# A change to a kernel

A Trainium2 kernel in raw Bass. Each change is traced through the code before it is run; then its result is given, and at the end why.

## The inputs

From the reference program:

~~~python
D_MODEL = 1024
BATCH = 1
SEQ = 1024
DEPTH = 1
GRID_W = 64
HEAD_DIM = 64
RW_HEADS = 4
RW_WIDTH = RW_HEADS * HEAD_DIM
RW_DECAY_RANK = 32
RW_ICLR_RANK = 32
RW_GATE_RANK = 64
RW_GN_EPS = 64e-5
NA_HEADS = 4
NA_WIDTH = NA_HEADS * HEAD_DIM
NA_WIN_ROWS = 8
NA_WIN_COLS = 16
MLA_HEADS = 8
MLA_Q_RANK = 256
MLA_KV_RANK = 128
MLA_NOPE_DIM = 64
MLA_ROPE_DIM = 32
MLA_V_DIM = 64
MLA_WIDTH = MLA_HEADS * MLA_V_DIM
ROPE_THETA = 10000.0
Q_BLOCK = 128
MIX_WIDTH = RW_WIDTH + NA_WIDTH + MLA_WIDTH
RW_IN = 3 * RW_WIDTH + 2 * RW_DECAY_RANK + 2 * RW_ICLR_RANK + RW_GATE_RANK
NA_IN = 3 * NA_WIDTH
MLA_IN = MLA_Q_RANK + MLA_KV_RANK + MLA_ROPE_DIM
IN_WIDTH = RW_IN + NA_IN + MLA_IN
D_FF = -(-8 * D_MODEL // (3 * 256)) * 256
DN_ALPHA = (2 * DEPTH) ** 0.25
DN_BETA = (8 * DEPTH) ** -0.25
LN_EPS = 1e-5
RMS_EPS = 1e-6
NEG_INF = -1e30
kernel_name = "hybrid_rwkv7_natten2d_mla_encoder"
~~~

The reference program's inputs, by name, type and shape:

~~~text
x: float32 [1, 1024, 1024]
ln_in_g: float32 [1024]
ln_in_b: float32 [1024]
w_in: float32 [1, 1024, 2144]
rw_mu: float32 [1, 2, 960]
rw_w0: float32 [1, 2, 256]
rw_w2: float32 [1, 2, 32, 256]
rw_a0: float32 [1, 2, 256]
rw_a2: float32 [1, 2, 32, 256]
rw_g2: float32 [1, 64, 256]
rw_k_k: float32 [1, 256]
rw_k_a: float32 [1, 256]
rw_r_k: float32 [1, 4, 64]
rw_gn_g: float32 [1, 256]
rw_gn_b: float32 [1, 256]
na_rpb: float32 [1, 4, 15, 31]
mla_q_norm_g: float32 [1, 256]
mla_w_q_b: float32 [1, 256, 768]
mla_kv_norm_g: float32 [1, 128]
mla_w_kv_b: float32 [1, 128, 1024]
w_out: float32 [1, 1024, 1024]
ln1_g: float32 [1, 1024]
ln1_b: float32 [1, 1024]
w_ffn_gate: float32 [1, 1024, 2816]
w_ffn_up: float32 [1, 1024, 2816]
w_ffn_down: float32 [1, 2816, 1024]
ln2_g: float32 [1, 1024]
ln2_b: float32 [1, 1024]
~~~

## The kernel

This version passes the check below. Parts that the changes do not touch are left out, as marked.

~~~python
from contextlib import ExitStack
import concourse.bass as bass
from concourse import mybir
F32 = mybir.dt.float32
F32R = mybir.dt.float32r
ALU = mybir.AluOpType
ACT = mybir.ActivationFunctionType
AX = mybir.AxisListType
ds = bass.ds
P = 128
T = 1024
D = 1024
NT = T // P
KT = D // P
HALF = 512
# ... lines 16 to 18 left out
LN_EPS, RMS_EPS, GN_EPS = 1e-5, 1e-6, 64e-5
ALPHA = 2 ** 0.25
DECAY_SCALE = 0.6065306597126334
M_R, M_K, M_V, M_LORA, M_GATE, M_NQ, M_NK, M_CQ, M_CKV = 0, 2, 4, 6, 7, 8, 10, 12, 14
NM = 15
NSHIFT = 8
PW = T + 2
LEVELS = 5
C_ID, C_HEADS, C_ONES, C_REC_F, C_REC_B, C_BEFORE_F, C_BEFORE_B, C_LV = 0, 1, 2, 3, 4, 5, 6, 7
# ... lines 28 to 31 left out
PARAMS = {}
def _params():
    at = 0
# ... lines 35 to 102 left out
        elif kind in TOGETHER:
            banks[job] = (4 + turn[0], 6 + turn[1])
            turn = [1 - turn[0], 1 - turn[1]]
        elif kind in LEVEL_JOBS:
            banks[job] = (4 + 2 * d + turn[d],)
            turn[d] = 1 - turn[d]
        elif kind in ("A", "KR", "R"):
# ... lines 110 to 115 left out
    last, before = {}, {}
    for job in PLAN:
        before[job] = sorted({last[b] for b in banks[job] if b in last})
# ... lines 119 to 123 left out
        self.eng, self.sem, self.base, self.n = eng, sem, 0, 0
    def add(self, ins):
        ins.then_inc(self.sem, 1)
        self.n += 1
    def wait(self):
        self.eng.wait_ge(self.sem, self.base + self.n)
# ... lines 130 to 135 left out
def hybrid_encoder(nc, a, out):
    with ExitStack() as ctx:
        def sb(name, cols, dt=F32):
            return ctx.enter_context(nc.sbuf_tensor(name, [P, cols], dt))
        def sem(name):
            return ctx.enter_context(nc.semaphore(name))
# ... lines 142 to 149 left out
        arena = sb("arena", guard_at + 2 * T + 896)
        X0, MIX0, PR0 = 0, 8192, 16384
        HT0 = (PR0 + NM * PW + 7) // 8 * 8
        VN0 = HT0 + 8192
        WK0 = VN0 + 2048
        def reg(at, cols):
            return arena[:, at:at + cols]
        def rounded(name, at, cols):
            return nc.alloc_sbuf_tensor_at(name, [P, cols], F32R, offset=arena_at + 4 * at)[:, :]
        def cst(c, n=1):
            return consts[:, c * P:(c + n) * P]
        def pcol(name, i=0, rows=slice(0, P)):
            at, n = PARAMS[name]
            assert i < n
            return par[rows, at + i:at + i + 1]
# ... lines 165 to 168 left out
        v_na = reg(VN0, 2048).rearrange("p (t c) -> p t c", t=NT)
        NSLOT = 2
# ... lines 171 to 173 left out
        h_hi = [rounded(f"h_hi{k}", HT0 + 1024 * k, 1024) for k in range(KT)]
        h_lo = [rounded(f"h_lo{k}", MIX0 + 1024 * k, 1024) for k in range(KT)]
# ... lines 176 to 178 left out
        wv_parts = [rounded(f"wv_parts{n}", at, 1024) for n, at in
                    enumerate((WK0 + 1024, WK0 + 2048, guard_at, WK0))]
        def wv_part(n, part):
            return wv_parts[n].rearrange("p (k s c) -> p k s c", k=2, s=2)[:, :, part, :]
# ... lines 183 to 191 left out
        NU = 32
# ... lines 193 to 195 left out
        rope_sb = reg(HT0, T)
        q_hi = [rounded(f"q_hi{b}", HT0 + 2048 + 1024 * b, T) for b in range(2)]
        k_hi = [rounded(f"k_hi{b}", HT0 + 4096 + 1024 * b, T) for b in range(2)]
        q_lo = [rounded(f"q_lo{b}", (guard_at + 1152, VN0 + 128)[b], T) for b in range(2)]
        k_lo = [rounded(f"k_lo{b}", (guard_at + 128, HT0 + 1024)[b], T) for b in range(2)]
        q_raw = [reg((guard_at + 1152, VN0 + 128)[b], T) for b in range(2)]
        k_raw = reg(guard_at + 128, T)
        vh = [reg(HT0 + 6144 + 1024 * b, 1024).rearrange("p (t c) -> p t c", t=NT) for b in range(2)]
        NE = 3
        e_ring = [reg(WK0 + 128 + 1024 * j, T) for j in range(NE)]
        w_q = [reg(guard_at + 2 * T + 128 + 256 * b, 256).rearrange("p (k c) -> p k c", k=2) for b in range(2)]
        w_kv = [reg(guard_at + 2 * T + 640 + P * b, P) for b in range(2)]
        max_row = reg(HT0, 2 * P).rearrange("p (b c) -> p b c", b=2)
        inv_sum = reg(VN0 + 1152, T)
        last_sums = reg(guard_at + 128, T)
        g_max = stats[:, 136:152].rearrange("p (b c) -> p b c", b=2)
        HEADS = 8
        MLA_SCALE = 96 ** -0.5
        def tok(m):
            return proj[:, m, 1:1 + T]
        def halves(ap):
            return ap.rearrange("p (h c) -> p h c", h=NH)
        sh = reg(X0, 8192).rearrange("p (m t) -> p m t", m=NSHIFT)
        r_sh, k_sh, v_sh2, lora_sh, gate_sh = sh[:, 0:2], sh[:, 2:4], sh[:, 4:6], sh[:, 6], sh[:, 7]
        prod = reg(PR0, 16384).rearrange("p (s q t) -> p s q t", s=4, q=4)
        Rt, Kt, Bt, At = (prod[:, j] for j in range(4))
        gate_o = reg(PR0 + 16384, 2048).rearrange("p (h t) -> p h t", h=2)
        bonus = reg(PR0 + 18432, 2048).rearrange("p (h t) -> p h t", h=2)
        ST0 = PR0 + 20480
# ... lines 225 to 231 stand in the diff
        sfac = stats[:, 184:216].rearrange("p (q c) -> p q c", q=4)
        one_less_ka = stats[:, 216:218]
        middle = stats[:, 256:288].rearrange("p (q c) -> p q c", q=4)
# ... lines 235 to 238 left out
        at = [ST0, ST0 + 10240]
        free = [(X0, 4096), (X0 + 6144, 2048)]
        def small(cols):
            if at[0] + cols <= at[1]:
                at[0] += cols
                return reg(at[0] - cols, cols)
            at[0], n = free.pop(0)
            at[1] = at[0] + n
            return small(cols)
        def heads4(cols=P):
# ... lines 249 to 258 left out
        at[:] = free.pop(0)
        at[1] += at[0]
# ... lines 261 to 263 left out
        at[:] = free.pop(0)
        at[1] += at[0]
        Us = [pairs2() for d in range(2)]
        G6 = [heads4(64) for d in range(2)]
        def at_chunk(d, i):
            j = i if d == 0 else NT - 1 - i
            return slice(P * j, P * j + P)
        def keys(tile, d, hp, i, e):
            return tile[64 * e:64 * e + 64, 2 * d + hp, at_chunk(d, i)]
        def quads(d, p):
            even, odd = slice(64 * p, 64 * p + 32), slice(64 * p + 32, 64 * p + 64)
            return (even, odd) if d == 0 else (odd, even)
        def halves_of(d):
            low, high = slice(0, 64), slice(64, 128)
# ... lines 278 to 280 left out
        own_block = cst(C_BLOCK).rearrange("p (k c) -> p k c", c=32).unsqueeze(1).to_broadcast([P, 4, 4, 32])
# ... lines 282 to 290 left out
        W_OUT_AT = (44 * 1024, 45 * 1024, guard_at + 1792, 16 * 1024, 17 * 1024, 18 * 1024, 19 * 1024, 46 * 1024)
        W_OUT_EARLY = (3, 4, 5, 6)
        def w_out_half(k, hf):
            at = W_OUT_AT[k] + HALF * (1 - hf if k in (5, 6) else hf)
# ... lines 295 to 327 left out
        left_ring = [[rounded(f"left{n}_{part}", 1024 * (28 + n) + HALF * j, HALF) for j, part in enumerate(("hi", "lo"))]
                     for n in range(NSLOTS)]
        right_ring = [[rounded(f"right{n}_{part}", 1024 * (16 + 2 * n + j), 1024) for j, part in enumerate(("hi", "lo"))]
                      for n in range(2)]
        left_last = [[rounded_part(f"left_last{f}_{part}", act_place(f, n), HALF, HALF) for n, part in enumerate(("hi", "lo"))]
# ... lines 333 to 339 left out
        def right_part(p, part):
            phase, f, w = p
            if phase == 3:
                return right_last[f][part]
            n = 1 - w if phase == 1 else w
            return right_ring[(HF * phase + f) % 2][part][:, HALF * n:HALF * n + HALF]
# ... lines 346 to 354 left out
        psum = ctx.enter_context(nc.psum_tensor("psum", [P, 8, HALF], F32))
        def bank(b, cols=HALF, rows=slice(0, P)):
            return psum[rows, b, 0:cols]
# ... lines 358 to 373 left out
        ln_tr, h_tmp_ready, h_hi_ready, h_lo_ready = sem("ln_tr"), [sem("h_tmp_a"), sem("h_tmp_v")], sem("h_hi_ready"), sem("h_lo_ready")
        resid_ready, spilled = sem("resid_ready"), sem("spilled")
        weights_in = [sem(f"weights_in{s}") for s in range(4)]
# ... lines 377 to 383 stand in the diff
                                                            sem("na_max_ready"), sem("na_e_ready"))
        na_inv_ready, na_tr, na_et_ready, na_pv, na_o_ready, na_ot, na_mixed = (sem("na_inv_ready"), sem("na_tr"), sem("na_et_ready"), sem("na_pv"),
                                                                  sem("na_o_ready"), sem("na_ot"), sem("na_mixed"))
        rope_in, sq_ready, ms_done, ms_ready, ms_sd, lat_ready = (sem("rope_in"), sem("sq_ready"), sem("ms_done"),
                                                                  sem("ms_ready"), sem("ms_sd"), sem("lat_ready"))
# ... lines 389 to 398 left out
        lora_in, shift_done, lora_act, nrm_sq, nrm_done, nrm_sd, kk_ready, z_done, z_sig = (
            sem("lora_in"), sem("shift_done"), sem("lora_act"), sem("nrm_sq"), sem("nrm_done"), sem("nrm_sd"),
            sem("kk_ready"), sem("z_done"), sem("z_sig"))
# ... lines 402 to 441 left out
        def gate_loaded(eng, f):
            eng.wait_ge(weights_in[f % 2], 16 * (NM // 2 + (f + 1) % 2) + 16 * (f // 2 + 1))
# ... lines 444 to 459 left out
        def _(sp):
# ... lines 461 to 467 left out
            sp.dma_start(wv_raw, a["w_nv"]).then_inc(wv_in, 16)
# ... lines 469 to 472 left out
            sp.wait_ge(p_lo_ready, NM - 2)
            sp.dma_start(w_raw[0], a["w_in"][NM - 1]).then_inc(weights_in[0], 16)
            sp.wait_ge(wv_lo_ready, 4)
            sp.dma_start(lora_w, a["lora"][:, 0:8, :]).then_inc(lora_in, 16)
            sp.wait_ge(vproj_done, NT)
# ... lines 478 to 481 left out
            sp.wait_ge(na_pv, NU)
# ... lines 483 to 497 left out
            sp.dma_start(gate_w, a["lora"][:, 8:10, :]).then_inc(lora_in, 16)
# ... lines 499 to 520 left out
            def put_out(f):
                sp.wait_ge(ff_ready, count_at(2, f, 1))
                sp.wait_ge(first_sums, f // 2 + 1)
                sp.dma_start(act_dram[:, T * f:T * f + T], part_of(ACT_PLACES[f % KEPT], 0, T)).then_inc(act_out, 16)
# ... lines 525 to 545 left out
            def bring_back(f):
                sp.dma_start(reg(1024 * BACK_PLACES[f], T), act_dram[:, T * f:T * f + T]).then_inc(rows_in_place[f // 4], 16)
# ... lines 548 to 599 left out
        def _(pool):
# ... lines 601 to 604 left out
            pool.memset(proj[:, 0:NSHIFT, 0:1], 0.0).then_inc(pads, 1)
            pool.memset(proj[:, 0:NSHIFT, T + 1:T + 2], 0.0).then_inc(pads, 1)
# ... lines 607 to 615 left out
            pool.wait_ge(vproj_done, NT)
            own.add(pool.memset(q_diag[:, :, :], 0.0))
            own.wait()
            pool.wait_ge(evac_a, NM + NSLOT)
            pool.wait_ge(evac_v, NM + NSLOT)
            for n in range(NU):
# ... lines 622 to 624 left out
                for e in range(2):
                    rows = slice(64 * e, 64 * e + 64)
                    pool.tensor_copy(q_diag[rows, n % 2, 64 * e:64 * e + 64],
                                     proj[rows, M_NQ + hp, 1 + 64 * row:1 + 64 * row + 64]).then_inc(q_diag_ready, 1)
            pool.wait_ge(q_diag_ready, 2 * NU)
            pool.wait_ge(na_ot, NU)
            for b in range(2):
                pool.memset(vh[b][:, :, 64:128], 1.0).then_inc(v_ones, 1)
                pool.wait_ge(v_ones, 2 * b + 1)
# ... lines 634 to 640 stand in the diff
                own.add(pool.tensor_tensor(Bt[:, q], Kt[:, q], kk[:, hp], ALU.mult))
                own.wait()
                own.add(pool.tensor_scalar(Bt[:, q], Bt[:, q], -1.0, None, ALU.mult))
                own.add(pool.tensor_scalar(Kt[:, q], Kt[:, q], pcol("k_a", hp), one_less_ka[:, hp:hp + 1],
                                           ALU.mult, ALU.add))
                own.wait()
                own.add(pool.tensor_tensor(Kt[:, q], Kt[:, q], k_sh[:, hp], ALU.mult))
# ... lines 648 to 654 left out
            def level(d, m, i):
# ... lines 656 to 660 left out
                pool.tensor_tensor(Lev[d][m % 2], Araw[i % 2][d], four_heads(cst((C_LV if d == 0 else C_LVT) + m - 1)),
# ... lines 662 to 671 left out
            def own_blocks(full, compact, which, i):
                for d in range(2):
                    pool.wait_ge(xt_ready, XTC_AT[d, 4, i])
                    rows64 = halves_of(d)[which]
                    for at in (rows64.start, rows64.start + 32):
                        rows = slice(at, at + 32)
# ... lines 678 to 699 left out
        def _(act):
            def sd_in(hf):
                act.wait_ge(var_ready, hf + 1)
                act.activation(sd[:, 4 * hf:4 * hf + 4], mv[:, 4 * hf:4 * hf + 4, 1], ACT.Sqrt).then_inc(sd_ready, 1)
            def p_hi(j):
                act.wait_ge(weights_in[j % 2], 16 * (j // 2) + 16)
                act.activation(w_parts[j % 2][0], w_raw[j % 2], ACT.Copy).then_inc(p_hi_ready, 1)
            def wv_hi(n):
                act.activation(wv_part(n, 0), wv_raw[:, 2 * n:2 * n + 2, :], ACT.Copy).then_inc(wv_hi_ready, 1)
            for hf in range(2):
# ... lines 710 to 713 left out
                def copy_even(k):
# ... lines 715 to 717 left out
                    act.activation(h_tmp[k % 4], bank(4 + k % 4 if hf else k), ACT.Identity,
                                   bias=pcol("ln_in_b", k), scale=pcol("ln_in_g", k)).then_inc(h_tmp_ready[0], 1)
                copy_even(0)
                for k in range(KT):
                    act.wait_ge(h_tmp_ready[k % 2], 4 * hf + k // 2 + 1)
                    act.activation(h_hi[k][:, hf * HALF:(hf + 1) * HALF], h_tmp[k % 4], ACT.Copy).then_inc(h_hi_ready, 1)
# ... lines 724 to 727 left out
            act.sem_inc(evac_a, NSLOT)
            for j in range(NM):
                act.wait_ge(proj_done, j + 1 + NSLOT)
# ... lines 731 to 766 stand in the diff
                    act.wait_ge(na_max_ready, n + 1)
                    if n >= 2:
                        act.wait_ge(na_tr, n - 1)
# ... lines 770 to 773 left out
                if 2 <= n <= NU + 1:
# ... lines 775 to 778 left out
                    act.activation(na_et[:, u % 2], bank(2 + u % 2), ACT.Copy).then_inc(na_et_ready, 1)
                if 4 <= n <= NU + 3:
# ... lines 781 to 786 left out
                    for e in range(2):
                        rows = slice(64 * e, 64 * e + 64)
                        act.activation(na_o[rows, b], psum[rows, 4 + b, 64 * e:64 * e + 64], ACT.Copy,
                                       scale=na_inv[rows, u % 8:u % 8 + 1]).then_inc(na_o_ready, 1)
                if n >= 5:
# ... lines 792 to 794 left out
                    for e in range(2):
                        act.activation(mix[64 * e:64 * e + 64, 2 + hp, 64 * row:64 * row + 64],
                                       psum[0:64, 6 + b, 64 * e:64 * e + 64], ACT.Copy).then_inc(na_mixed, 1)
            def copy_queries(i, b):
                act.wait_ge(pr_q, 2 * i + (b + 1))
                act.activation(halves(q_hi[b][0:64, :]), psum[0:64, 0:2, :], ACT.Copy).then_inc(q_nope, 1)
            def copy_keys(i, b):
                act.wait_ge(pr_k, 2 * i + (b + 1))
                act.activation(halves(k_hi[b][0:64, :]), psum[0:64, 2:4, :], ACT.Copy).then_inc(k_nope, 1)
                act.wait_ge(pr_v, 2 * i + (b + 1))
                act.activation(vh[b][:, :, 0:64], psum[:, 4:6, :].rearrange("p h (t c) -> p (h t) c", c=P)[:, :, 64:128],
                               ACT.Copy).then_inc(v_ready, 1)
                act.wait_ge(q_rope, 2 * i + (b + 1))
                act.activation(q_hi[b][64:96, :], q_raw[b][64:96, :], ACT.Copy).then_inc(q_rounded, 1)
            def copy_max(i, b):
                act.wait_ge(mt_done, 2 * i + (b + 1))
                act.activation(max_row[0:NT, b, :], psum[0:NT, 4, 0:P], ACT.Copy).then_inc(mt_copied, 1)
                act.wait_ge(max_in[b], 16 * i + 16)
                act.activation(q_hi[b][96:97, :], q_raw[b][96:97, :], ACT.Copy).then_inc(max_ready, 1)
            def decays(q):
# ... lines 815 to 818 left out
                def exp(dst, src, sign):
                    act.activation(dst, src, ACT.Exp, scale=sign * DECAY_SCALE).then_inc(ex_ready, 1)
# ... lines 821 to 829 left out
            def head_exps(i, b, ahead, ahead2, with_decays=False, last=False):
                for kt in range(NT):
# ... lines 832 to 836 left out
                    act.activation(halves(e_ring[kt % NE]), psum[:, 2 * (kt % 2):2 * (kt % 2) + 2, :], ACT.Exp,
                                   scale=MLA_SCALE).then_inc(e_ready, 1)
# ... lines 839 to 845 left out
                act.activation(halves((last_sums if last else inv_sum)[64 * b:64 * b + 64, :]), psum[64:128, 6:8, :],
                               ACT.Copy).then_inc(sums_copied, 1)
# ... lines 848 to 862 left out
            for hp in range(2):
                act.wait_ge(gate_done, hp + 1)
                act.activation(halves(gate_o[:, hp]), psum[:, 4 + 2 * hp:6 + 2 * hp, :], ACT.Copy).then_inc(gate_ready, 1)
# ... lines 866 to 894 left out
            for hp in range(2):
                act.wait_ge(gn_centred, hp + 1)
                act.activation(Bt[:, hp], At[:, hp], ACT.Square).then_inc(gn_sq, 1)
            for hp in range(2):
                act.wait_ge(gn_ms, hp + 1)
                act.activation(Bt[:, hp], Bt[:, hp], ACT.Sqrt).then_inc(gn_sd, 1)
            def part_to_hi(f, p):
# ... lines 902 to 910 left out
                at = 0 if p in (1, 5, 6) else HALF
                act.activation(part_ring[(FF_AT[f, p] - 1) % NPARTS][0], raw[:, at:at + HALF], ACT.Copy).then_inc(part_hi, 1)
            def sd1(hf):
                act.wait_ge(var_ready, NH + hf + 1)
                act.activation(sd[:, 4 * hf:4 * hf + 4], mv[:, 4 * hf:4 * hf + 4, 1], ACT.Sqrt).then_inc(sd_ready, 1)
            def turned(hf, n):
                k = (n + 4 * hf) % KT
                act.wait_ge(ln_tr, 2 * KT + 8 * hf + n + 1)
                if hf == 0:
                    act.activation(h_raw[0][:, HALF * k:HALF * k + HALF], bank(n % 4), ACT.Identity,
                                   bias=pcol("ln1_b", k), scale=pcol("ln1_g", k)).then_inc(h_tmp_ready[0], 1)
                else:
                    act.activation(h_raw[1][:, HALF * k:HALF * k + HALF], bank(TURN_BANKS[n % 4]), ACT.Identity,
                                   bias=pcol("ln1_b", k), scale=pcol("ln1_g", k)).then_inc(h_tmp_ready[0], 1)
            def turned_hi(hf, n):
# ... lines 926 to 928 left out
                act.activation(h_part[p][0][k % 4 // 2][:, HALF * (k % 2):HALF * (k % 2) + HALF], h_raw[hf][:, HALF * k:HALF * k + HALF],
                               ACT.Copy).then_inc(h_hi_ready, 1)
            def sum_hi(p, i):
# ... lines 932 to 936 left out
                act.activation(h_part[p][0][i], T_SUMS[p][:, 1024 * i:1024 * i + 1024], ACT.Copy).then_inc(h_hi_ready, 1)
# ... lines 938 to 1007 left out
            def left_hi(p):
# ... lines 1009 to 1019 left out
                act.activation(left_parts(p)[0], left_raw(p), ACT.Copy).then_inc(left_hi_ready, 1)
            def right_hi(step):
# ... lines 1022 to 1032 left out
                act.activation(right_parts(step)[0], right_raw(step), ACT.Copy).then_inc(right_hi_ready, 1)
# ... lines 1034 to 1063 left out
            for t in range(NT):
                act.wait_ge(means2, t + 1)
                act.activation(unused2, resid2[t], ACT.Square, bias=less_mean[:, t:t + 1],
                               accum_out=squares[:, t:t + 1]).then_inc(squares2, 1)
                act.wait_ge(squares2, t + 1)
                act.activation(sd[:, t:t + 1], squares[:, t:t + 1], ACT.Sqrt, bias=eps2, scale=1.0 / D).then_inc(sd_ready, 1)
        @block.vector
        def _(v):
            own = Chain(v, dve)
            def normalise_in(hf):
# ... lines 1074 to 1083 left out
                own.add(v.reciprocal(rs[:, 4 * hf:4 * hf + 4], sd[:, 4 * hf:4 * hf + 4]))
# ... lines 1085 to 1091 left out
            for hf in range(2):
# ... lines 1093 to 1096 left out
                for k in range(0, KT, 2):
                    v.wait_ge(ln_tr, 8 * hf + k + 2)
                    v.tensor_scalar(h_tmp[k % 4 + 1], bank(5 + k % 4 if hf else k + 1), pcol("ln_in_g", k + 1),
                                    pcol("ln_in_b", k + 1), ALU.mult, ALU.add).then_inc(h_tmp_ready[1], 1)
                    for j in range(k, k + 2):
                        v.wait_ge(h_hi_ready, 8 * hf + j + 1)
                        v.tensor_tensor(h_lo[j][:, hf * HALF:(hf + 1) * HALF], h_tmp[j % 4],
                                        h_hi[j][:, hf * HALF:(hf + 1) * HALF], ALU.subtract).then_inc(h_lo_ready, 1)
                if hf == 0:
                    p_lo(1)
            v.sem_inc(evac_v, NSLOT)
            keep_c = stats[:, 224:224 + NSHIFT]
            own.add(v.tensor_tensor(keep_c, par[:, PARAMS["mu0"][0]:PARAMS["mu0"][0] + NSHIFT],
                                    par[:, PARAMS["mu1"][0]:PARAMS["mu1"][0] + NSHIFT], ALU.add))
            own.wait()
            own.add(v.tensor_scalar(keep_c, keep_c, -1.0, 1.0, ALU.mult, ALU.add))
# ... lines 1113 to 1125 stand in the diff
                        v.wait_ge(spilled, 16)
                    v.wait_ge(evac_a, m + 1 + NSLOT)
                    v.wait_ge(evac_v, m + 1 + NSLOT)
                    own.add(v.tensor_scalar(sh[:, m], tok(m), keep_c[:, m:m + 1], None, ALU.mult))
                    own.wait()
                    own.add(v.scalar_tensor_tensor(out=sh[:, m], in0=proj[:, m, 0:T], scalar=pcol("mu0", m),
                                                   in1=sh[:, m], op0=ALU.mult, op1=ALU.add))
                    own.wait()
                    v.scalar_tensor_tensor(out=sh[:, m], in0=proj[:, m, 2:T + 2], scalar=pcol("mu1", m),
                                           in1=sh[:, m], op0=ALU.mult, op1=ALU.add).then_inc(shift_done, 1)
                if j == NM - 2:
                    for n in range(4):
# ... lines 1138 to 1147 stand in the diff
            v.wait_ge(bias_in, 16)
            v.wait_ge(const_in, 16)
            flat = na_bias.rearrange("p h r c -> p (h r) c")
            keep = cst(C_COLS)[:, 0:64].unsqueeze(1).to_broadcast([P, 2 * NDR, 64])
            fill = cst(C_COLS)[:, 64:128].unsqueeze(1).to_broadcast([P, 2 * NDR, 64])
            own.add(v.tensor_tensor(flat, flat, keep, ALU.mult))
# ... lines 1154 to 1186 stand in the diff
                    v.wait_ge(na_s_done, n + 1)
                    if n >= 2:
                        v.wait_ge(na_e_ready, n - 1)
                    v.scalar_tensor_tensor(out=na_s[:, b], in0=bank(b), scalar=0.125,
# ... lines 1191 to 1195 left out
                if n >= 3:
                    u = n - 3
                    v.wait_ge(na_e_ready, u + 1)
                    v.reciprocal(na_inv[:, u % 8:u % 8 + 1], na_sum[:, u % 8:u % 8 + 1]).then_inc(na_inv_ready, 1)
            v.wait_ge(rope_in, 16)
            v.tensor_tensor(k_raw[64:96, :], gate_sh[64:96], rope_sb[64:96, :], ALU.mult).then_inc(kpe_ready, 1)
            v.tensor_tensor(e_ring[0][64:96, :], gate_sh[96:128], rope_sb[96:128, :], ALU.mult).then_inc(kpe_ready, 1)
            v.wait_ge(kpe_ready, 2)
            v.tensor_tensor(k_raw[64:96, :], k_raw[64:96, :], e_ring[0][64:96, :], ALU.add).then_inc(kpe_ready, 1)
# ... lines 1205 to 1210 left out
            def head_parts(i, b, before=False):
                v.wait_ge(pr_q, 2 * i + (b + 1))
                turned = halves(q_raw[b][64:96, :])
                own.add(v.tensor_tensor(turned, psum[64:96, 0:2, :], halves(rope_sb[64:96, :]), ALU.mult))
                own.wait()
                own.add(v.tensor_tensor(psum[64:96, 0:2, :], psum[96:128, 0:2, :], halves(rope_sb[96:128, :]), ALU.mult))
# ... lines 1217 to 1219 left out
                v.tensor_tensor(halves(q_lo[b][0:64, :]), psum[0:64, 0:2, :], halves(q_hi[b][0:64, :]),
                                ALU.subtract).then_inc(q_split, 1)
                v.wait_ge(k_nope, 2 * i + (b + 1))
                v.tensor_tensor(halves(k_lo[b][0:64, :]), psum[0:64, 2:4, :], halves(k_hi[b][0:64, :]),
# ... lines 1224 to 1228 left out
            def sums(q):
                x = by_chunk(Rt[:, q])
                for c in range(NT):
                    own.add(v.tensor_tensor_scan(x[:, c], cst(C_ONES), x[:, c], 0.0, ALU.mult, ALU.add))
# ... lines 1233 to 1292 left out
            for q in range(4):
                hp = q % 2
                if q < 2:
                    v.tensor_tensor(by_chunk(At[:, q])[:, :, 0], by_chunk(kk[:, hp])[:, :, 0], lead[:, q],
                                    ALU.mult).then_inc(prods_ready, 1)
                    v.tensor_tensor(by_chunk(At[:, q])[:, :, 1:P], by_chunk(Rt[:, q])[:, :, 0:P - 1],
                                    by_chunk(kk[:, hp])[:, :, 1:P], ALU.mult).then_inc(prods_ready, 1)
                else:
                    v.tensor_tensor(At[:, q], Rt[:, q], kk[:, hp], ALU.mult).then_inc(prods_ready, 1)
# ... lines 1302 to 1395 left out
            for hp in range(2):
                v.wait_ge(gn_mean, hp + 1)
                v.scalar_tensor_tensor(out=halves(At[:, hp]), in0=psum[:, 2 * hp:2 * hp + 2, :], scalar=-1.0 / 64,
                                       in1=halves(y_out[:, hp]), op0=ALU.mult, op1=ALU.add).then_inc(gn_centred, 1)
# ... lines 1400 to 1440 left out
            def part(ap, i):
                return ap[:, 1024 * i:1024 * i + 1024]
            def sum5(i):
                v.wait_ge(h_tmp_ready[0], KT + 8)
                v.wait_ge(h_tmp_ready[1], KT + 8)
                v.tensor_tensor(part(b_first[1], i), part(b_first[1], i), part(b_first[0], i), ALU.subtract).then_inc(t_sums, 1)
            def sum6(i):
                v.wait_ge(t_sums, i + 1)
                v.wait_ge(h_lo_ready, 2 * KT + 12)
                v.tensor_tensor(part(b_second[1], i), part(b_second[1], i), part(b_first[1], i), ALU.subtract).then_inc(t_sums, 1)
            def sum7(i):
                v.wait_ge(t_sums, 2 + i + 1)
                v.tensor_tensor(part(b_first[0], i), part(b_second[1], i), part(b_first[0], i), ALU.subtract).then_inc(t_sums, 1)
            def sum4(i):
                v.tensor_tensor(part(b_second[0], i), part(b_second[0], i), part(b_second[1], i), ALU.subtract).then_inc(t_sums, 1)
            def sum_lo(p, i):
# ... lines 1457 to 1461 left out
                v.tensor_tensor(h_part[p][1][i], part(T_SUMS[p], i), h_part[p][0][i], ALU.subtract).then_inc(h_lo_ready, 1)
            def part_to_lo(f, p):
                raw = {1: raw_gate, 6: raw_gate, 2: raw_gate, 3: raw_gate, 7: raw_gate, 5: raw_up, 4: raw_up}[p][f % 2]
                at = 0 if p in (1, 5, 6) else HALF
                hi, lo = part_ring[(FF_AT[f, p] - 1) % NPARTS]
                v.wait_ge(part_hi, FF_AT[f, p])
                v.tensor_tensor(lo, raw[:, at:at + HALF], hi, ALU.subtract).then_inc(part_lo, 1)
# ... lines 1469 to 1758 left out
        def _(pe):
# ... lines 1760 to 1769 left out
            def first_project(b, hf):
                pe.wait_ge(p_lo_ready, b + 1)
                w_hi_b, w_lo_b = w_parts[b]
                for k in range(KT):
                    pe.wait_ge(h_lo_ready, 8 * hf + k + 1)
                    for n, (w, x) in enumerate(((w_hi_b, h_hi), (w_hi_b, h_lo), (w_lo_b, h_hi))):
# ... lines 1776 to 1778 left out
            pe.sem_inc(proj_done, NSLOT)
# ... lines 1780 to 1785 left out
            def project(b, i, j):
                pe.wait_ge(p_lo_ready, 2 * i + (j + 1))
                pe.wait_ge(evac_a, 2 * i + (j + 1))
                pe.wait_ge(evac_v, 2 * i + (j + 1))
                w_hi_b, w_lo_b = w_parts[b]
                for hf in range(NH):
                    cols = slice(hf * HALF, (hf + 1) * HALF)
                    for k in range(KT):
                        for n, (w, x) in enumerate(((w_hi_b, h_hi), (w_hi_b, h_lo), (w_lo_b, h_hi))):
                            mm = pe.matmul(bank(2 * b + hf), w[:, P * k:P * k + P], x[k][:, cols],
                                           start=(k == 0 and n == 0), stop=(k == KT - 1 and n == 2))
                mm.then_inc(proj_done, 1)
# ... lines 1798 to 1814 stand in the diff
                return mm
            def low_rank(j):
# ... lines 1817 to 1843 stand in the diff
                    row, hp, b = n // 2, n % 2, n % 2
                    first = window(row)[0]
                    pe.wait_ge(q_diag_ready, 2 * (n + 1))
# ... lines 1847 to 1850 left out
                if 2 <= n <= NU + 1:
# ... lines 1852 to 1858 left out
                if 3 <= n <= NU + 2:
# ... lines 1860 to 1862 left out
                    vals = v_sh if first % 2 else v_na
# ... lines 1864 to 1870 left out
                if n >= 5:
                    u = n - 5
                    pe.wait_ge(na_o_ready, 2 * (u + 1))
                    if u >= 2:
# ... lines 1875 to 1881 stand in the diff
                    for k in range(2):
                        mm = pe.matmul(bank(hf), w_q[b][:, k, :], tok(M_CQ + k)[:, hf * HALF:(hf + 1) * HALF],
                                       start=(k == 0), stop=(k == 1))
                mm.then_inc(pr_q, 1)
            def project_k(i, b):
                for hf in range(NH):
                    mm = pe.matmul(bank(2 + hf, rows=slice(0, 64)), w_kv[b][:, 0:64],
                                   tok(M_CKV)[:, hf * HALF:(hf + 1) * HALF], start=True, stop=True)
                mm.then_inc(pr_k, 1)
            def head_values(i, b):
                for t in range(NT):
                    mm = pe.matmul(psum[:, 4 + t // 4, t % 4 * P:t % 4 * P + P], tok(M_CKV)[:, t * P:(t + 1) * P],
# ... lines 1894 to 1909 left out
            def scores(i, b, kt, ahead):
# ... lines 1911 to 1918 left out
                keys_at = slice(kt * P, (kt + 1) * P)
                for n, (k_part, q_part, rows) in enumerate(((k_hi, q_hi, 97), (k_hi, q_lo, 96), (k_lo, q_hi, 96))):
# ... lines 1921 to 1974 left out
            pe.wait_ge(lora_in, 32)
            for hp in range(2):
                over_channels(4 + 2 * hp, gate_w[:, hp, :], gate_sh).then_inc(gate_done, 1)
            for hp in range(2):
                pe.wait_ge(rk_ready, hp + 1)
                pe.wait_ge(gate_ready, hp + 1)
                over_channels(4 + 2 * hp, cst(C_HEADS), bonus[:, hp]).then_inc(bonus_done, 1)
# ... lines 1982 to 2115 left out
            for hp in range(2):
                over_channels(2 * hp, cst(C_HEADS), y_out[:, hp]).then_inc(gn_mean, 1)
# ... lines 2118 to 2131 left out
            for hp in range(2):
                pe.wait_ge(gn_sq, hp + 1)
                over_channels(2 * hp, cst(C_HEADS), Bt[:, hp]).then_inc(gn_var, 1)
# ... lines 2135 to 2253 left out
    own = 32 * (row // 32) + np.arange(32)[None, :]
# ... lines 2255 to 2272 left out
def layout(x, ln_in_g, ln_in_b, w_in, rw_mu, rw_w0, rw_w2, rw_a0, rw_a2, rw_g2, rw_k_k, rw_k_a,
# ... lines 2274 to 2281 left out
    cols = list(range(0, 960)) + list(range(pe0, pe0 + 32)) + list(range(pe0 + 16, pe0 + 32)) + \
# ... lines 2283 to 2287 left out
    def put(name, v):
        at, n = PARAMS[name]
# ... lines 2290 to 2306 left out
        for hp in range(2):
            lora[2 * d + hp, 32 * d:32 * d + 32] = np.asarray(rw_w2)[0, d][:, hp * P:(hp + 1) * P]
            lora[4 + 2 * d + hp, 64 + 32 * d:96 + 32 * d] = np.asarray(rw_a2)[0, d][:, hp * P:(hp + 1) * P]
    for hp in range(2):
# ... lines 2311 to 2335 left out
~~~

## The check

Each version is built for the chip and then run in the instruction-level simulator with its race detector on. The run must end, and the outputs must be finite and agree with the reference within bounds. A version can fail by a data race, a semaphore race, a deadlock, NaN or inf, wrong values, a read of memory that it has not written, or a refusal by the build. The simulator fills memory that was never written with NaN and refuses most reads of bytes that still belong to an earlier tile.

## Change 1, to the kernel above

~~~diff
--- before.py
+++ after.py
@@ -225,7 +225,9 @@
         kk = reg(MIX0, 2048).rearrange("p (h t) -> p h t", h=2)
         half = lora_sh
         lora_w = reg(guard_at + 1024, 1024).rearrange("p (j c) -> p j c", j=8)
-        key_norm = [reg(MIX0 + 4096 + 1024 * b, T) for b in range(2)]
+        key_norm = [tok(m) for m in (M_LORA, M_GATE)]
+        lat_sq = [reg(WK0 + 3072, T), reg(WK0 + 4096, T), tok(M_V)]
+        V_BANKS = (2, 3, 0, 1)
         gate_w = reg(guard_at + 1152, 256).rearrange("p (j c) -> p j c", j=2)
         y_out = mix[:, 0:2]
         gfac = stats[:, 152:184].rearrange("p (q c) -> p q c", q=4)
@@ -377,7 +379,7 @@
         p_hi_ready, p_lo_ready, wv_hi_ready, wv_lo_ready = (sem("p_hi_ready"), sem("p_lo_ready"), sem("wv_hi_ready"),
                                                             sem("wv_lo_ready"))
         proj_done, evac_a, evac_v = sem("proj_done"), sem("evac_a"), sem("evac_v")
-        wv_in, vproj_done, v_evac, v_half, pads, shifted = (sem("wv_in"), sem("vproj_done"), sem("v_evac"), sem("v_half"), sem("pads"),
+        wv_in, vproj_done, v_evac, pads, shifted = (sem("wv_in"), sem("vproj_done"), sem("v_evac"), sem("pads"),
                                                     sem("shifted"))
         bias_in, q_diag_ready = sem("bias_in"), sem("q_diag_ready")
         na_s_done, na_s_biased, na_max_ready, na_e_ready = (sem("na_s_done"), sem("na_s_biased"),
@@ -634,7 +636,7 @@
                 pool.memset(k_hi[b][96:97, :].bitcast(F32), 1.0).then_inc(v_ones, 1)
                 pool.wait_ge(v_ones, 2 * b + 2)
             pool.wait_ge(z_sig, 8)
-            pool.wait_ge(kk_ready, 8)
+            pool.wait_ge(kk_ready, 2)
             pool.wait_ge(s_done, 1)
             for q in range(4):
                 hp = q % 2
@@ -731,36 +733,44 @@
                 act.activation(proj[:, j, 1:1 + HALF], bank(2 * (j % 2)), ACT.Copy).then_inc(evac_a, 1)
                 if j + 2 < NM:
                     p_hi(j + 2)
-                if j == NM - 2:
+                if j == 9:
+                    act.wait_ge(shift_done, 2)
+                    act.activation(lora_sh[0:64], lora_sh[0:64], ACT.Tanh).then_inc(lora_act, 1)
+                    act.activation(gate_sh[0:64], gate_sh[0:64], ACT.Sigmoid).then_inc(lora_act, 1)
+                elif j == 11:
+                    act.wait_ge(shift_done, 4)
+                    for hp in range(2):
+                        act.activation(key_norm[hp], k_sh[:, hp], ACT.Square, scale=pcol("k_k", hp)).then_inc(nrm_sq, 1)
+                elif j == NM - 2:
                     act.wait_ge(wv_in, 16)
                     act.wait_ge(p_lo_ready, NM)
                     for n in range(4):
                         if n == 2:
                             act.wait_ge(wv_lo_ready, 2)
                         wv_hi(n)
+                    for hp in range(2):
+                        act.wait_ge(nrm_done, hp + 1)
+                        act.activation(halves(key_norm[hp]), psum[:, 4 + 2 * hp:6 + 2 * hp, :], ACT.Sqrt).then_inc(nrm_sd, 1)
+            for j, m in enumerate((M_CQ, M_CQ + 1, M_CKV)):
+                act.wait_ge(evac_a, m + 1 + NSLOT)
+                act.wait_ge(evac_v, m + 1 + NSLOT)
+                if m == M_CKV:
+                    act.wait_ge(shift_done, NSHIFT)
+                act.activation(lat_sq[j], tok(m), ACT.Square).then_inc(sq_ready, 1)
             for t in range(NT):
                 act.wait_ge(vproj_done, t + 1)
-                act.activation(v_na[:, t, :], bank(t, 256), ACT.Copy).then_inc(v_half, 1)
-            act.wait_ge(shift_done, 2)
-            act.activation(lora_sh[0:64], lora_sh[0:64], ACT.Tanh).then_inc(lora_act, 1)
-            act.activation(gate_sh[0:64], gate_sh[0:64], ACT.Sigmoid).then_inc(lora_act, 1)
-            act.wait_ge(shift_done, NSHIFT)
-            for hp in range(2):
-                act.activation(key_norm[hp], k_sh[:, hp], ACT.Square, scale=pcol("k_k", hp)).then_inc(nrm_sq, 1)
-            act.wait_ge(evac_v, NM + NSLOT)
-            for j, m in enumerate((M_CQ, M_CQ + 1, M_CKV)):
-                act.activation(e_ring[j], tok(m), ACT.Square).then_inc(sq_ready, 1)
-            for hp in range(2):
-                act.wait_ge(nrm_done, hp + 1)
-                act.activation(halves(key_norm[hp]), psum[:, 2 * hp:2 * hp + 2, :], ACT.Sqrt).then_inc(nrm_sd, 1)
+                act.activation(v_na[:, t, :], bank(V_BANKS[t % 4], 256), ACT.Copy).then_inc(v_evac, 1)
+                if t == 4:
+                    for j in range(2):
+                        act.wait_ge(ms_ready, j + 1)
+                        act.activation(lat_sq[j], lat_sq[j], ACT.Sqrt).then_inc(ms_sd, 1)
             for j in range(8):
                 act.wait_ge(z_done, j + 1)
+                if j == 6:
+                    act.wait_ge(kk_ready, 2)
                 b = 2 * (j % 2) + 4
                 act.activation(halves((Rt if j < 4 else Kt)[:, j % 4]), psum[:, b:b + 2, :], ACT.Sigmoid,
                                bias=pcol("w0" if j < 4 else "a0", j % 4)).then_inc(z_sig, 1)
-            for j in range(2):
-                act.wait_ge(ms_ready, j + 1)
-                act.activation(e_ring[j], e_ring[j], ACT.Sqrt).then_inc(ms_sd, 1)
             for n in range(NU + 5):
                 if n < NU:
                     b = n % 2
@@ -1113,13 +1123,20 @@
             ka = PARAMS["k_a"][0]
             own.add(v.tensor_scalar(one_less_ka, par[:, ka:ka + 2], -1.0, 1.0, ALU.mult, ALU.add))
             own.wait()
-            behind = NM - NSHIFT
+            def inverse_norm(hp):
+                v.wait_ge(nrm_sd, hp + 1)
+                own.add(v.tensor_scalar(key_norm[hp], key_norm[hp], 1e-12, None, ALU.max))
+                own.wait()
+                own.add(v.reciprocal(key_norm[hp], key_norm[hp]))
+            behind = NM - 1 - NSHIFT
             for j in range(NM):
+                if j == NM - 1:
+                    inverse_norm(0)
                 v.wait_ge(proj_done, j + 1 + NSLOT)
                 v.tensor_copy(proj[:, j, 1 + HALF:1 + T], bank(2 * (j % 2) + 1)).then_inc(evac_v, 1)
                 if j + 2 < NM:
                     p_lo(j + 2)
-                if j >= behind:
+                if behind <= j < NM - 1:
                     m = (M_LORA, M_GATE, 2, 3, 0, 1, 4, 5)[j - behind]
                     if j == behind:
                         v.wait_ge(pads, 2)
@@ -1138,10 +1155,26 @@
                         v.wait_ge(wv_hi_ready, n + 1)
                         v.tensor_tensor(wv_part(n, 1), wv_raw[:, 2 * n:2 * n + 2, :], wv_part(n, 0),
                                         ALU.subtract).then_inc(wv_lo_ready, 1)
-            for t in range(NT):
-                v.wait_ge(v_half, t + 1)
-                v.tensor_tensor(v_na[:, t, :], psum[:, t, 256:512], v_na[:, t, :], ALU.add).then_inc(v_evac, 1)
+            inverse_norm(1)
+            for j, n in enumerate((2, 1)):
+                v.wait_ge(ms_done, 2 * j + 2)
+                v.tensor_scalar(halves(lat_sq[j]), psum[:, 4 + 2 * j:6 + 2 * j, :], 1.0 / (n * P), RMS_EPS,
+                                ALU.mult, ALU.add).then_inc(ms_ready, 1)
+            def unit_latents(j):
+                v.wait_ge(ms_sd, j + 1)
+                own.add(v.reciprocal(lat_sq[j], lat_sq[j]))
+                own.wait()
+                for k in range(2 - j):
+                    lat = tok((M_CQ, M_CKV)[j] + k)
+                    v.scalar_tensor_tensor(out=lat, in0=lat, scalar=pcol(("qn_g", "kvn_g")[j], k),
+                                           in1=lat_sq[j], op0=ALU.mult, op1=ALU.mult).then_inc(lat_ready, 1)
+            for j in range(2):
+                unit_latents(j)
             v.wait_ge(vproj_done, NT)
+            own.wait()
+            for hp in range(2):
+                v.scalar_tensor_tensor(out=kk[:, hp], in0=k_sh[:, hp], scalar=pcol("k_k", hp),
+                                       in1=key_norm[hp], op0=ALU.mult, op1=ALU.mult).then_inc(kk_ready, 1)
             v.wait_ge(v_evac, NT)
             v.tensor_copy(v_sh[0:64], v_na[64:128, 0:NT - 1, :]).then_inc(shifted, 1)
             v.tensor_copy(v_sh[64:128], v_na[0:64, 1:NT, :]).then_inc(shifted, 1)
@@ -1154,33 +1187,7 @@
             own.wait()
             own.add(v.tensor_tensor(flat, flat, fill, ALU.add))
             own.wait()
-            for j, n in enumerate((2, 1)):
-                v.wait_ge(ms_done, 2 * j + 2)
-                v.tensor_scalar(halves(e_ring[j]), psum[:, 2 * j:2 * j + 2, :], 1.0 / (n * P), RMS_EPS,
-                                ALU.mult, ALU.add).then_inc(ms_ready, 1)
-            def unit_keys(hp, c):
-                cols = slice(256 * c, 256 * c + 256)
-                if c == 0:
-                    v.wait_ge(nrm_sd, hp + 1)
-                own.add(v.tensor_scalar(key_norm[hp][:, cols], key_norm[hp][:, cols], 1e-12, None, ALU.max))
-                own.wait()
-                own.add(v.reciprocal(key_norm[hp][:, cols], key_norm[hp][:, cols]))
-                own.wait()
-                v.scalar_tensor_tensor(out=kk[:, hp, cols], in0=k_sh[:, hp, cols], scalar=pcol("k_k", hp),
-                                       in1=key_norm[hp][:, cols], op0=ALU.mult, op1=ALU.mult).then_inc(kk_ready, 1)
-            def unit_latents(j, c):
-                cols = slice(256 * c, 256 * c + 256)
-                if c == 0:
-                    v.wait_ge(ms_sd, j + 1)
-                own.add(v.reciprocal(e_ring[j][:, cols], e_ring[j][:, cols]))
-                own.wait()
-                for k in range(2 - j):
-                    lat = tok((M_CQ, M_CKV)[j] + k)[:, cols]
-                    v.scalar_tensor_tensor(out=lat, in0=lat, scalar=pcol(("qn_g", "kvn_g")[j], k),
-                                           in1=e_ring[j][:, cols], op0=ALU.mult, op1=ALU.mult).then_inc(lat_ready, 1)
             for n in range(NU + 3):
-                if n < NU and n % 2:
-                    (unit_keys if n < 16 else unit_latents)(n // 8 % 2, n // 2 % 4)
                 if n < NU:
                     row, hp, b = n // 2, n % 2, n % 2
                     dr = window(row)[1]
@@ -1798,17 +1805,6 @@
             with pe.Fori(0, NM // 2 - 1) as i:
                 for b in range(2):
                     project(b, i, b + 2)
-            project(0, 0, NM - 1)
-            pe.wait_ge(wv_lo_ready, 4)
-            pe.wait_ge(evac_a, NM + NSLOT)
-            pe.wait_ge(evac_v, NM + NSLOT)
-            for t in range(NT):
-                for k in range(KT):
-                    for n, x in enumerate((h_hi, h_lo)):
-                        mm = pe.matmul(bank(t), x[k][:, t * P:(t + 1) * P],
-                                       wv_parts[k // 2][:, HALF * (k % 2):HALF * (k % 2) + HALF],
-                                       start=(k == 0 and n == 0), stop=(k == KT - 1 and n == 1))
-                mm.then_inc(vproj_done, 1)
             def over_channels(b, weights, rhs):
                 for hf in range(NH):
                     mm = pe.matmul(bank(b + hf), weights, rhs[:, hf * HALF:(hf + 1) * HALF], start=True, stop=True)
@@ -1817,27 +1813,44 @@
                 if j >= 2:
                     pe.wait_ge(z_sig, j - 1)
                 over_channels(2 * (j % 2) + 4, lora_w[:, j, :], lora_sh).then_inc(z_done, 1)
-            pe.wait_ge(v_evac, NT)
+            def token_values(t):
+                b = V_BANKS[t % 4]
+                if t < 4:
+                    pe.wait_ge(evac_a, NM + NSLOT - (t < 2))
+                    pe.wait_ge(evac_v, NM + NSLOT - (t < 2))
+                else:
+                    pe.wait_ge(v_evac, t - 3)
+                for k in range(KT):
+                    for n, (x, part) in enumerate(((h_hi, 0), (h_hi, 1), (h_lo, 0))):
+                        at = HALF * (k % 2) + 256 * part
+                        mm = pe.matmul(bank(b, 256), x[k][:, t * P:(t + 1) * P], wv_parts[k // 2][:, at:at + 256],
+                                       start=(k == 0 and n == 0), stop=(k == KT - 1 and n == 2))
+                mm.then_inc(vproj_done, 1)
             pe.wait_ge(const_in, 16)
-            pe.wait_ge(lora_in, 16)
-            pe.wait_ge(lora_act, 2)
-            for j in range(2):
-                low_rank(j)
             for hp in range(2):
                 pe.wait_ge(nrm_sq, hp + 1)
-                over_channels(2 * hp, cst(C_HEADS), key_norm[hp]).then_inc(nrm_done, 1)
+                over_channels(4 + 2 * hp, cst(C_HEADS), key_norm[hp]).then_inc(nrm_done, 1)
+            project(0, 0, NM - 1)
+            pe.wait_ge(wv_lo_ready, 4)
+            for t in range(2):
+                token_values(t)
             pe.wait_ge(sq_ready, 3)
             for j, tiles_of in enumerate(((0, 1), (2,))):
                 pe.wait_ge(nrm_sd, j + 1)
                 for hf in range(NH):
                     for n, m in enumerate(tiles_of):
-                        mm = pe.matmul(bank(2 * j + hf), cst(C_ONES), e_ring[m][:, hf * HALF:(hf + 1) * HALF],
+                        mm = pe.matmul(bank(4 + 2 * j + hf), cst(C_ONES), lat_sq[m][:, hf * HALF:(hf + 1) * HALF],
                                        start=(n == 0), stop=(n == len(tiles_of) - 1))
                     mm.then_inc(ms_done, 1)
-            for j in range(2, 8):
+            for t in range(2, NT):
+                token_values(t)
+            pe.wait_ge(lora_in, 16)
+            pe.wait_ge(lora_act, 2)
+            pe.wait_ge(ms_ready, 2)
+            for j in range(8):
                 low_rank(j)
             pe.wait_ge(shifted, 2)
-            pe.wait_ge(ms_ready, 2)
+            pe.wait_ge(v_evac, NT)
             pe.wait_ge(z_sig, 8)
             for n in range(NU + 5):
                 if n < NU:
@@ -1875,7 +1888,7 @@
                         pe.wait_ge(na_mixed, 2 * (u - 1))
                     pe.transpose(psum[0:64, 6 + u % 2, 0:P], na_o[:, u % 2], ident).then_inc(na_ot, 1)
             pe.wait_ge(na_mixed, 2 * NU)
-            pe.wait_ge(lat_ready, 12)
+            pe.wait_ge(lat_ready, 3)
             def project_q(i, b):
                 pe.wait_ge(weights_in[2 + b], 32 * i + 32)
                 for hf in range(NH):
~~~

### Trace

1. The hunks, in order.
- Buffers: `key_norm` becomes `tok(6)`, `tok(7)`. `lat_sq` is WK0+3072, WK0+4096 and `tok(4)`. `V_BANKS = (2, 3, 0, 1)`.
- Semaphores: `v_half` is dropped.
- Pool: `kk_ready` wait goes from 8 to 2.
- Act: tanh/sigmoid at j=9, key squares at j=11, key Sqrt at j=13, latent squares after the loop. Act alone evacuates v, latent Sqrt comes at t=4, and a `kk_ready` wait is added at j=6 of the sigmoids.
- Vector: `behind` 7→6, `inverse_norm`, latents, then `kk`. The work inside the NA loop goes.
- PE: norms in banks 4–7 before projection 14; values take three terms of 256 columns in four banks; latent sums in banks 4–7; low rank last. `lat_ready` 12→3.

2. Shifts. With `behind` = 15−1−8 = 6, j = 6..13 handles m = 6,7,2,3,0,1,4,5, so all eight occur. At j=6, m=6 needs `evac` 9 = 2+7, which j=6 itself gives. At j=9, m=3 needs 6. The last trip, j=13, m=5 needs 8. The `pads` and `spilled` waits still precede the first write. `shift_done` reaches 8.

3. Do the early Act operations read finished data? At j=9, `shift_done` 2 means m=6 and 7. At j=11, 4 means 2 and 3 as well, which is `k_sh`. The squares overwrite `tok(6)` and `tok(7)`, whose last shift reads are within the first two counts. Vector reaches its j=9 shift needing only `proj_done` 12 and `p_hi(11)`, issued by Act at j=9 before its own wait. No cycle.

4. Norm path and deadlock. PE runs projections 2..13, then waits `nrm_sq` 1 and 2, produced at Act j=11. Projection 13 needs `evac_a` 14, given by Act j=11 before the squares. Act j=13 waits `p_lo_ready` 15 (Vector j=12), `wv_lo_ready` 2 (Vector j=13), then `nrm_done`. None needs projection 14. Vector j=14 starts with `inverse_norm(0)` on `nrm_sd` 1, from Act j=13. Projection 14 needs `evac` 15 and `p_lo_ready` 15, already met. The chain is acyclic, provided `const_in` arrives without needing later work. The line that starts that DMA is left out, so this stays open.

5. Value banks. Projection 13 uses banks 2,3 and 14 uses 0,1. For t=0,1 in banks 2,3 the wait is 15+2−1 = 16, exactly the evacuation of j=13 by both engines. t=2,3 wait 17, the evacuation of j=14. t=4 waits `v_evac` 1, when bank 2 was read; t=7 waits 4, bank 1. Count 8 is reached at t=7. Columns `512*(k%2)+256*part` agree with `wv_part`'s `(k s c)` view. Terms hi·hi, hi·lo, lo·hi drop only lo·lo, as in `project`.

6. Banks 4–7. The norm sums go there, Act reads them, then `nrm_sd` j+1 guards the latent sums in banks 4+2j and 5+2j. Vector reads those after `ms_done` 2 and 4. `low_rank` starts after `ms_ready` 2, the last of these reads. Its own `z_sig` waits follow. The Trainium skill's PSUM page says two engines in one bank and quadrant collide; each handover here is by semaphore.

7. Latent squares. Act waits `evac` 15, 16, 17 for m = 12, 13, 14; the third goes to `tok(4)` after `shift_done` 8. Could WK0+3072..5120 still be holding projection weights? Act has left j=14, so `proj_done` 17 was met and every projection matmul has finished. `wv_parts` end at WK0+3072, so they do not overlap. Does `wv_raw` lie there? Its placement is left out; `lora_w` at guard_at+1024 is loaded after `wv_lo_ready` 4, which fits a raw buffer at `guard_at`, though it does not prove it.

8. Latent chain. Vector overwrites `lat_sq[0]` after `ms_done` 2 (PE finished reading 0 and 1) and `lat_sq[1]` after 4. Act takes Sqrt at t=4 after `vproj_done` 5 and `ms_ready`. PE reaches t=4 with `v_evac` 1, given earlier by Act. Vector waits `ms_sd`, with nothing behind it that Act needs before it gives `ms_sd`. `own.wait()` separates the reciprocal from its use. Increments: 2+1 = 3, equal to PE's `lat_ready` 3.

9. `kk` at MIX0 covers `h_lo[0]` and `h_lo[1]`. Its writes follow `vproj_done` 8, after the last `h_lo` matmul. `own.wait()` covers both norm reciprocals. `k_sh` was written by Vector itself; the Trainium skill's VectorE page warns that program order alone does not make this safe, but `nrm_sd` follows Act's `shift_done` 4, so completion is carried back. Two increments serve both waits on 2.

10. Does anything overwrite the new `key_norm` too soon? `prod` starts at PR0, as does `proj`. `tok(6)` is PR0+6157..7180 and `tok(7)` 7183..8206. `Kt[:, 2]` is 6144..7167, `Kt[:, 3]` 7168..8191. Act writes them at j=6 and 7, behind the new `act.wait_ge(kk_ready, 2)`. `Kt[:, 1]` ends at 6143, short of 6157. `Bt` starts at 8192 and Pool writes it after `kk_ready` 2. `tok(4)`, 4105..5128, meets `Kt[:, 0]` and `Kt[:, 1]` at j=4,5; its one PE read precedes `z_done` in PE order, where matmuls complete in order. `kk_ready` depends on values, not on later sigmoids, so no cycle.

11. Later users of WK0+3072..5120. Old `e_ring` reached only WK0+3200. Buffers for the neighbourhood attention, and DMAs after `sp.wait_ge(vproj_done, NT)`, are in left-out lines. `vproj_done` 8 does not order Vector's latent reads of `lat_sq`, so a DMA or Pool memset placed there on that wait would race. No printed line puts one there; `q_diag`, `na_bias` and `v_sh` addresses are not shown.

12. Value handover. Act writes `v_na[t]` after `vproj_done` t+1; Vector copies to `v_sh` after `v_evac` 8. PE's attention waits `shifted` 2, `v_evac` 8 and `z_sig` 8 before reusing banks 0–3. `lora_act` 2 and `lora_in` 16 precede `low_rank`. `tok` operands are fp32 at 4-byte multiples, legal for matmul and activation.

13. Forecast: every printed handover closes. The riskiest new access is the key norm inside `proj`, closed by the `kk_ready` wait at j=6; next is `lat_sq` in memory whose later tenants are unseen, and the earlier need for `const_in`. A pass is the likelier result, with a data race the main alternative.

Verdict before the run: it passes the check (chance of passing: 75 in 100).

### Result

The version passed the check.

## Why change 1 passed

A near version failed with a data race:

~~~text
RaceCondition: Single-core race (core 0)
READ(arena) without proper synchronization with prior op WRITE(arena) which is Activation instruction #66, but this READ is only synchronized with Activation instructions through #64.
Prior Instruction I-1424 : ACT Activation wait:S[proj_done]>=17 out=[dt.float32@arena_set+30749:[[50080, 128], [1, 512]]] in=[dt.float32@psum_set:[[4096, 128], [1, 512]], 0, 1, 0] func=ActivationFunctionType.Copy  update:S[evac_a]++1
[cut]
~~~

From that version to this one:

~~~diff
--- before.py
+++ after.py
@@ -753,4 +753,5 @@
                         act.activation(halves(key_norm[hp]), psum[:, 4 + 2 * hp:6 + 2 * hp, :], ACT.Sqrt).then_inc(nrm_sd, 1)
             for j, m in enumerate((M_CQ, M_CQ + 1, M_CKV)):
+                act.wait_ge(evac_a, m + 1 + NSLOT)
                 act.wait_ge(evac_v, m + 1 + NSLOT)
                 if m == M_CKV:
~~~

The place most likely to break is an Act read of what Act itself has just written. Each `tok(m)` is written half by Act (`proj[:, j, 1:1 + HALF]`, counted by `evac_a`) and half by Vector (`evac_v`). In the base kernel the latent squares came after `act.wait_ge(vproj_done, t + 1)`, and PE began the values only after `pe.wait_ge(evac_a, NM + NSLOT)`. So Act's writes were known complete. The change moves the squares ahead of the value loop, which removes that cover.

`act.wait_ge(evac_a, m + 1 + NSLOT)` restores it: 15, 16 and 17 for m = 12, 13 and 14. The near version lacks only this line. Its message names the prior write at arena offset 30749 with `S[proj_done]>=17`. PR0 + 14·1026 + 1 = 30749, so this is Act's half of `tok(M_CKV)`, from j = 14. The reading instruction is cut, but the one added line stands just before the Square, which at m = 14 reads these words. The counts fit: back from the copy at j = 14 as #66, #64 is the first key Sqrt, whose `nrm_sd` 1 Vector awaits in `inverse_norm(0)` before it gives `evac_v` 17. `evac_v` counts Vector only.

The deciding rule is the checker's, from the message: program order on Act does not order a read after a write. The Bass rules agree that same-engine waits are often required. The simulator's pass does not settle the chip.

The trace in hindsight. The forecast was right. Step 7 decided it with "Act waits `evac` 15, 16, 17 for m = 12, 13, 14". It did not say that the `evac_a` half guards Act's own write, and step 13 ranked the `kk_ready` wait first.

One step is false. Step 7: "`wv_parts` end at WK0+3072". One of them starts at `guard_at` and ends at `guard_at + 1024`. With the printed row of 50080, `guard_at` is 47136, which equals WK0+5120, where `lat_sq[1]` ends, so the two touch without overlapping.

`wv_raw`'s place in step 7 was a guess. Steps 4 and 11 left `const_in` and later tenants to unseen lines; the run shows no deadlock and no race from them.

To carry over. When a change moves a read on one engine earlier, find which wait proved that engine's own writes complete; if it was an indirect one through another engine and the read no longer comes after it, check that another wait that covers the write, such as one on the write's own semaphore, or an explicit drain replaces it.
